# A change to a kernel

A Trainium2 kernel in raw Bass. Each change is traced through the code before it is run; then its result is given, and at the end why.

## The inputs

From the reference program:

~~~python
D_MODEL = 1024
BATCH = 1
SEQ = 256
DEPTH = 2
GRID_W = 64
NA_HEADS = 8
NA_HEAD_DIM = 64
NA_WIDTH = NA_HEADS * NA_HEAD_DIM
NA_KR_MAX = 8
NA_KW = 16
HY_WIDTH = 512
HY_SHORT = 3
HY_POS_BANDS = 16
HY_POS_DIM = 1 + 2 * HY_POS_BANDS
HY_FFN_HIDDEN = 64
HY_DECAY_TARGET = 1e-2
HY_FAST_PCT = 0.3
HY_SLOW_PCT = 1.5
HY_FILTER_SCALE = 0.03
N_BRANCHES = 2
IN_WIDTH = 3 * NA_WIDTH + 3 * HY_WIDTH + N_BRANCHES * D_MODEL
PEER_HEADS = 8
PEER_NKEYS = 128
PEER_N = PEER_NKEYS * PEER_NKEYS
PEER_DKEY = 256
PEER_TOPK = 16
PEER_CHUNK = 128
EPS = 1e-6
kernel_name = "hybrid_na_hyena_peer_encoder"
_drawn_inputs = setup_inputs
def setup_inputs(seed: int = 0) -> dict:
    key = jax.random.key(seed)
    ks = iter(jax.random.split(key, 32))
    def nrm(shape, scale):
        return jax.random.normal(next(ks), shape, jnp.float32) * scale
    return {
        "x": nrm((BATCH, SEQ, D_MODEL), 1.0),
        "norm1_g": 1.0 + nrm((DEPTH, D_MODEL), 0.02),
        "w_in": nrm((DEPTH, D_MODEL, IN_WIDTH), D_MODEL ** -0.5),
        "gate_b": nrm((DEPTH, N_BRANCHES, D_MODEL), 0.02),
        "na_q_g": 1.0 + nrm((DEPTH, NA_HEAD_DIM), 0.02),
        "na_k_g": 1.0 + nrm((DEPTH, NA_HEAD_DIM), 0.02),
        "na_rpb": nrm((DEPTH, NA_HEADS, 2 * NA_KR_MAX - 1, 2 * NA_KW - 1), 0.02),
        "hy_conv_w": nrm((DEPTH, HY_SHORT, 3 * HY_WIDTH), HY_SHORT ** -0.5),
        "hy_conv_b": nrm((DEPTH, 3 * HY_WIDTH), 0.02),
        "hy_w1": nrm((DEPTH, HY_POS_DIM, HY_FFN_HIDDEN), HY_POS_DIM ** -0.5),
        "hy_b1": nrm((DEPTH, HY_FFN_HIDDEN), 0.02),
        "hy_freq": 1.0 + nrm((DEPTH, HY_FFN_HIDDEN), 0.02),
        "hy_w2": nrm((DEPTH, HY_FFN_HIDDEN, HY_FFN_HIDDEN), HY_FFN_HIDDEN ** -0.5),
        "hy_b2": nrm((DEPTH, HY_FFN_HIDDEN), 0.02),
        "hy_w3": nrm((DEPTH, HY_FFN_HIDDEN, 2 * HY_WIDTH), HY_FILTER_SCALE * HY_FFN_HIDDEN ** -0.5),
        "hy_bias": nrm((DEPTH, HY_WIDTH), 1.0),
        "w_up_na": nrm((DEPTH, NA_WIDTH, D_MODEL), NA_WIDTH ** -0.5),
        "w_up_hy": nrm((DEPTH, HY_WIDTH, D_MODEL), HY_WIDTH ** -0.5),
        "w_out": nrm((DEPTH, D_MODEL, D_MODEL), D_MODEL ** -0.5),
        "norm2_g": 1.0 + nrm((DEPTH, D_MODEL), 0.02),
        "peer_wq": nrm((DEPTH, D_MODEL, PEER_HEADS * PEER_DKEY), D_MODEL ** -0.5),
        "peer_subkeys": nrm((DEPTH, PEER_HEADS, 2, PEER_NKEYS, PEER_DKEY // 2), (PEER_DKEY // 2) ** -0.5),
        "peer_u": nrm((DEPTH, PEER_N, D_MODEL), D_MODEL ** -0.5),
        "peer_v": nrm((DEPTH, PEER_N, D_MODEL), D_MODEL ** -0.5),
    }
def setup_inputs(seed=0):
    import zlib
    import numpy as np
    out = dict(_drawn_inputs(seed))
    spreads = {}
    factors = {'gate_b': 8.0,
     'na_q_g': 8.0,
     'na_k_g': 8.0,
     'na_rpb': 8.0,
     'hy_b1': 8.0,
     'hy_freq': 8.0,
     'hy_b2': 8.0,
     'norm2_g': 8.0,
     'peer_wq': 2.918,
     'peer_subkeys': 2.918,
     'peer_u': 3.248,
     'peer_v': 2.905}
    for name, (base, spread) in spreads.items():
        noise = np.random.default_rng([zlib.crc32(name.encode()), seed]).standard_normal(out[name].shape)
        drawn = base * np.exp(spread * noise) if base else spread * noise
        out[name] = __import__('jax').numpy.asarray(drawn.astype(out[name].dtype))
    for name, factor in factors.items():
        out[name] = (out[name] * factor).astype(out[name].dtype)
    return out
~~~

## The kernel

This version passes the check below. Parts that the changes do not touch are left out, as marked.

~~~python
import math
from contextlib import ExitStack
import numpy as np
import concourse.bass as bass
from concourse import mybir
from concourse.alu_op_type import AluOpType as ALU
P = 128
D = 1024
S = 256
DEPTH = 2
GRID_W = 64
ROWS = S // GRID_W
NH = 8
HD = 64
KR_MAX = 8
KW = 16
HW = 512
BANDS = 16
POS = 1 + 2 * BANDS
FFN = 64
PH = 8
NK = 128
TOPK = 16
EPS = 1e-6
KT = D // P
TT = S // P
RING = 4
HT = D // 2
T_QK, T_V, T_HY, T_GATE = 0, 8, 12, 24
T_UP, T_OUT, T_WQ, T_U = 40, 48, 56, 72
T_VT = T_U + NK
TILES = T_VT + NK
# ... lines 33 to 41 left out
TOK = 4
# ... lines 43 to 45 left out
C_G1, C_G2, C_GB, C_QG, C_KG, C_CW, C_CB = 0, 8, 16, 32, 33, 34, 70
N_COLS = 82
QUAD = P // 4
# ... lines 49 to 63 left out
TABLE_SCALE = 2.0 ** 12
EXPERT_SCALE = 2.0 ** 8
ROW_SCALE = 2.0 ** 6
PRODUCT_SCALE = ROW_SCALE * TABLE_SCALE
MAGIC = 1.5 * 2.0 ** 23
TWO_PI_HI = 6.28125
TWO_PI_LO = 2.0 * math.pi - TWO_PI_HI
PI_BELOW = 3.1415925
# ... lines 72 to 77 left out
class Signal:
    def __init__(self, sem, per_layer):
        self.sem, self.per_layer = sem, per_layer
    def at(self, layer, count):
        return layer * self.per_layer + count
def encoder_kernel(nc, x_in, stream, subkeys, cols, ffn_cols, w1_in, w2_in, w3_in, skip_in, rpb_in,
                   pos_in, dft_in, decay_in, spread_in, mask_in, mats_in, iota_in, out):
    ctx = ExitStack()
    with ctx:
# ... lines 87 to 90 left out
        def sig(name, per_layer):
            return Signal(sem(name), per_layer)
# ... lines 93 to 103 left out
        iota = sb("iota", [P, P])
        iota_k = sb("iota_k", [P, TOPK])
        eps_col = sb("eps_col", [P, 1])
        iota_t = sb("iota_t", [P, NK, 2], FP16)
        cols_sb = sb("cols_sb", [P, DEPTH, N_COLS])
        half_gate_b = sb("half_gate_b", [P, DEPTH, 16])
# ... lines 110 to 118 left out
        bank = [ctx.enter_context(nc.psum_tensor(f"bank{i}", [P, 512], F32)) for i in range(8)]
        identity, mean_all, by_head = mats[:, 0, :], mats[:, 1, :], mats[:, 2, :]
        experts = arena[:, :].rearrange("p (j t) -> p j t", t=S)
        def part(kb, *dims, dt=F32):
            n = int(np.prod(dims))
            v = arena[:, int(kb * 256):int(kb * 256) + n]
            if dt != F32:
                v = v.bitcast(dt)
            names = "abcd"[:len(dims)]
            if len(dims) > 1:
                sizes = {c: d for c, d in zip(names[1:], dims[1:])}
                v = v.rearrange(f"p ({' '.join(names)}) -> p {' '.join(names)}", **sizes)
            return v
# ... lines 132 to 135 left out
        raw_hi = [None, halves("raw_hi1", 49), halves("raw_hi2", 8)]
        raw_lo = [None, halves("raw_lo1", 24), halves("raw_lo2", 16)]
# ... lines 138 to 144 left out
        qk_n = part(24, 8, S)
        v_tok = part(32, TT, HW)
        prod = part(36, TT, 2, HW)
# ... lines 148 to 154 stand in the diff
        w2 = part(73.25, FFN)
        ffn_col = part(73.5, 4)
        bias = part(77, TT, NH, S)
        scores = part(93, 2, TT, S)
        probs = part(97, 2, TT, S)
        qk_tmp = part(93, 3, S)
        spread = part(97, 2, P)
        even_part = part(69, 2, HW)
        probs_T = part(101, 2, TT, S)
        dft = part(105, 4, TT, P)
        decay = part(113, TT, HW)
        skip = part(74, HW)
        mask = part(117, S)
        pos = part(118, TT, P)
# ... lines 169 to 183 left out
        top_s = part(120, 2 * PH, TOPK)
        top_i = part(121, 2 * PH, TOPK, dt=U32)
        top_if = part(122, PH, 2, TOPK)
        place_f = part(123, PH * TOPK)
        best_i = part(123.5, PH, TOPK, dt=U32)
        rank = part(124, 2, PH * TOPK, dt=U32)
        rank_f = part(125, 2, PH * TOPK)
        best_all = part(126, TT, PH * TOPK)
        expd = part(127, TT, PH * TOPK)
        slots = norm_tmp[:, :, :].rearrange("p a b -> p (a b)").rearrange("p (t c s) -> p t c s", t=TT, c=3)
        keys_ps = bank[4][:, 0:NK]
        iota_ps = bank[4][:, NK:NK + TOPK]
        index_ps = bank[4][:, S:2 * S].rearrange("p (h s k) -> p h s k", s=2, k=TOPK)
        second_ps = bank[5][:, 0:PH * TOPK].rearrange("p (h k) -> p h k", k=TOPK)
# ... lines 198 to 203 stand in the diff
        attn_ps = [bank[7][:, 0:S]] * (NH // 2 - 1) + [bank[2][:, S:2 * S]]
        delta = [bank[2], bank[3], bank[4], bank[5]]
        def last_turned(tt, b):
# ... lines 207 to 217 left out
        iota_in_sbuf = sem("iota_in_sbuf")
        mats_loaded = sem("mats_loaded")
        x_loaded = [sem(f"x_loaded{b}") for b in range(KT // 2)]
        net_in = sig("net_in", 16 * 4)
# ... lines 222 to 236 left out
        tile_done = sig("tile_done", TILES)
# ... lines 238 to 241 left out
        gate_bias_ready = sem("gate_bias_ready")
# ... lines 243 to 249 left out
        h_made = sig("h_made", KT)
        h_hi_ready = sig("h_hi_ready", KT)
        h_ready = sig("h_ready", KT)
        ffn_done = sig("ffn_done", 2)
        arg_ready = sig("arg_ready", 2)
        sin_done = sig("sin_done", 2)
        tile_copied = sig("tile_copied", 36)
        q2_ready = sig("q2_ready", 2 * PH)
        v_ready = sig("v_ready", 2)
# ... lines 259 to 262 left out
        v_scale_ready = sig("v_scale_ready", 1)
# ... lines 264 to 274 left out
        probs_ready = sig("probs_ready", NH)
        pT_done = sig("pT_done", NH)
# ... lines 277 to 323 left out
        def _(sp):
# ... lines 325 to 334 left out
            def layer_loads(l):
# ... lines 336 to 338 left out
                def offsets(r):
                    qt, p0 = r // 2, (r % 2) * GRID_W
# ... lines 341 to 411 left out
        def _(pool):
# ... lines 413 to 417 left out
            def head_bias(l, h):
                if h == 0:
                    pool.wait_ge(tables_in.sem, tables_in.at(l, tables_in.per_layer))
                pool.tensor_tensor(bias[:, :, h, :], bias[:, :, h, :],
                                   mask.unsqueeze(1).to_broadcast([P, TT, S]), ALU.add).then_inc(bias_ready.sem, 1)
# ... lines 423 to 440 left out
        def _(act):
            steps = [0]
            def high_wait(l, i, tile):
                slot = ring_full[tile % RING]
                act.wait_ge(slot.sem, slot.at(l, i * 16 + 16 * (tile // RING + 1)))
                if tile >= RING:
                    act.wait_ge(tile_done.sem, tile_done.at(l, i * RING + (tile + 1 - RING)))
                elif l:
                    act.wait_ge(tile_done.sem, tile_done.at(l - 1, TILES + tile + 1 - RING))
# ... lines 450 to 467 left out
            act.dma_start(cols_sb[:, :, :], cols).then_inc(cols_in, 16)
            def act_layer(l):
                n_split = [0]
                col = cols_sb[:, l, :]
# ... lines 472 to 476 left out
                def link(ins):
                    steps[0] += 1
                    ins.then_inc(act_chain, 1)
                    act.wait_ge(act_chain, steps[0])
# ... lines 481 to 484 left out
                def tile_wait(tile):
                    act.wait_ge(tile_done.sem, tile_done.at(l, tile + 1))
                def split_behind(tile):
                    assert n_split[0] == tile + RING
                    split_next()
                def raw_high(n, k, src):
                    gain = (C_G1, C_G2)[n - 1]
                    nc.scalar.activation(raw_hi[n][:, k, :], src, ACT.Copy,
                                         scale=col[:, gain + k:gain + k + 1]).then_inc(raw_hi_ready.sem, 1)
# ... lines 494 to 522 left out
                def norm_high(n, pairs):
                    for b in pairs:
                        act.wait_ge(h_made.sem, h_made.at(l, (n - 1) * (KT // 2) + b + 1))
                        nc.scalar.activation(act_hi[:, 2 * b:2 * b + 2, :].rearrange("p a t -> p (a t)"),
                                             h_ps[b % 2][:, :], ACT.Copy).then_inc(h_hi_ready.sem, 1)
# ... lines 528 to 559 left out
                for m in range(8):
# ... lines 561 to 563 left out
                    nc.scalar.activation(qk_raw[:, m, :], bank[m % 4][:, 0:S], ACT.Copy, scale=1.0 / PRODUCT_SCALE)
                    nc.scalar.activation(qk_sq[:, m, :], bank[m % 4][:, 0:S], ACT.Square, scale=1.0 / PRODUCT_SCALE
                                         ).then_inc(tile_copied.sem, 1)
                    split_behind(T_QK + m)
                    if 4 <= m <= 6:
                        norm_high(1, ((0,), (1, 2), (3,))[m - 4])
                def hyena_in(n):
                    if l == 0 and n == 0:
# ... lines 572 to 578 stand in the diff
                    act.wait_ge(arg_ready.sem, arg_ready.at(l, n))
# ... lines 580 to 614 stand in the diff
                    act.wait_ge(scores_ready.sem, scores_ready.at(l, h + 1))
                    for qt in range(TT):
                        last = nc.scalar.activation(probs[:, h % 2, qt, :], scores[:, h % 2, qt, :], ACT.Exp,
                                                    bias=soft[:, h % 2, 0, qt:qt + 1],
                                                    accum_out=soft[:, h % 2, 1, qt:qt + 1])
                        if qt == 0:
                            link(last)
                    last.then_inc(exp_done.sem, 1)
                def keep_even(ri):
                    act.wait_ge(zf_done.sem, zf_done.at(l, 2 * ri + 1))
                    nc.scalar.activation(z_even[:, ri, :], bank[4 + 2 * ri][:, :], ACT.Copy
                                         ).then_inc(z_even_kept.sem, 1)
                load_table(ACT.Exp)
                hyena_in(10)
                head_exp(0)
                hyena_in(11)
                head_exp(1)
                if l == 0:
                    act.wait_ge(gate_bias_ready, 1)
                for h in range(NH):
                    gate(2 * h)
                    act.wait_ge(pT_done.sem, pT_done.at(l, h + 1))
                    nc.scalar.activation(probs_T[:, h % 2, :, :], bank[6][:, :].rearrange(
                        "p (k q) -> p k q", k=TT), ACT.Copy).then_inc(pT_ready.sem, 1)
# ... lines 639 to 656 left out
                def mixed_high(ct):
                    act.wait_ge(mixed_made.sem, mixed_made.at(l, ct + 1))
                    nc.scalar.activation(act_hi[:, 4 + ct, :].rearrange("p (t e) -> p e t", e=TT),
                                         bank[4 + ct][:, 0:S].rearrange("p (e t) -> p e t", e=TT), ACT.Copy,
                                         scale=ROW_SCALE).then_inc(mixed_hi_ready.sem, 1)
# ... lines 662 to 689 left out
                for n in range(8):
                    tt, g = n // 4, n % 4
                    act.wait_ge(score_done.sem, score_done.at(l, n + 1))
                    nc.scalar.activation(s_all[:, tt, g * 512:(g + 1) * 512], bank[4 + g][:, :], ACT.Copy,
                                         scale=1.0 / PRODUCT_SCALE).then_inc(score_copied.sem, 1)
                def gelu(i, n, to=None):
                    act.wait_ge(tile_done.sem, tile_done.at(l, i * RING + (T_U + n + 1)))
# ... lines 697 to 705 left out
                def expert_high(i, n):
                    nc.scalar.activation(e_hi[:, n % RING, :], experts[:, bass.ds(i * RING + n, 1), :].rearrange(
                        "p a t -> p (a t)"), ACT.Copy).then_inc(e_hi_ready.sem, 1)
                def late_gelu(i, n, to=fresh):
                    act.wait_ge(tile_done.sem, tile_done.at(l, i * RING + (T_U + ROUTED + n + 1)))
# ... lines 711 to 713 left out
                    nc.scalar.activation(to[n % 2], bank[n % 2][:, 0:S], ACT.Gelu_apprx_tanh,
                                         scale=1.0 / PRODUCT_SCALE).then_inc(gelu_done.sem, 1)
# ... lines 716 to 721 left out
                nc.scalar.activation(expd[:, :, :], expd[:, :, :], ACT.Exp).then_inc(expd_ready.sem, 1)
# ... lines 723 to 738 left out
                def v_parts(i, n):
                    act.wait_ge(tile_done.sem, tile_done.at(l, i * RING + (T_VT + n + 1)))
# ... lines 741 to 752 left out
            def sum_copy(l, half, tt):
                if half and l == DEPTH - 1:
                    act.wait_ge(early_sum.sem, early_sum.at(l, 1))
                elif half:
                    act.wait_ge(tile_done.sem, tile_done.at(l, TILES))
                else:
                    act.wait_ge(v_sum.sem, v_sum.at(l, 1))
                nc.scalar.activation(v_out[:, 2 * half + tt, :], bank[4 + 2 * half + tt][:, :], ACT.Copy,
                                     scale=1.0 / (EXPERT_SCALE * TABLE_SCALE)).then_inc(sum_by_act.sem, 1)
# ... lines 762 to 765 left out
            act.wait_ge(tile_done.sem, tile_done.at(DEPTH - 1, TILES))
            for j in range(2):
                nc.scalar.activation(v_out[:, 3, j * S:(j + 1) * S], bank[7][:, j * S:(j + 1) * S], ACT.Copy,
                                     scale=1.0 / (EXPERT_SCALE * TABLE_SCALE)).then_inc(sum_by_act.sem, 1)
        @block.vector
        def _(dve):
# ... lines 772 to 789 left out
            def dve_layer(l):
                col = cols_sb[:, min(l, DEPTH - 1), :]
                def link(ins):
                    count[0] += 1
                    ins.then_inc(dve_chain, 1)
                    dve.wait_ge(dve_chain, count[0])
# ... lines 796 to 818 left out
                def make_h(n, b):
                    gain = (C_G1, C_G2)[n - 1]
                    if b >= 2:
                        dve.wait_ge(h_ready.sem, h_ready.at(l, (n - 1) * (KT // 2) + b - 1))
# ... lines 823 to 826 left out
                    ins.then_inc(h_made.sem, 1)
                def h_low(n, b):
                    dve.wait_ge(h_hi_ready.sem, h_hi_ready.at(l, (n - 1) * (KT // 2) + b + 1))
                    two = slice(2 * b, 2 * b + 2)
                    V.tensor_tensor(act_lo[:, two, :].rearrange("p a t -> p (a t)"), h_ps[b % 2][:, :],
                                    act_hi[:, two, :].rearrange("p a t -> p (a t)"),
                                    ALU.subtract).then_inc(h_ready.sem, 1)
                def normalised(n, between):
                    make_h(n, 0)
                    make_h(n, 1)
                    between(0)
                    h_low(n, 0)
                    make_h(n, 2)
                    between(1)
                    h_low(n, 1)
                    make_h(n, 3)
                    between(2)
                    h_low(n, 2)
                    between(3)
                    h_low(n, 3)
                def attention_parts(p):
                    dve.wait_ge(pv_done.sem, pv_done.at(l, p + 1))
                    link(V.tensor_scalar(attn_hi[:, p, :], attn_ps[p], 1.0 / TABLE_SCALE, None, ALU.mult))
                    V.scalar_tensor_tensor(attn_lo[:, p, :], attn_ps[p], 1.0 / TABLE_SCALE, attn_hi[:, p, :],
# ... lines 851 to 863 stand in the diff
                    V.tensor_scalar(v_out[:, 1, :], bank[5][:, :], 1.0 / (EXPERT_SCALE * TABLE_SCALE), None, ALU.mult
                                    ).then_inc(sum_by_dve.sem, 1)
                def x_pair(b):
                    return xT[:, 2 * b:2 * b + 2, :].rearrange("p a t -> p (a t)")
                def add_delta(b, dst):
                    dve.wait_ge(delta_done.sem, delta_done.at(l - 1, b + 1))
                    V.tensor_tensor(dst, delta[b][:, :], x_pair(b), ALU.add).then_inc(x_summed.sem, 1)
# ... lines 871 to 875 left out
                if l == DEPTH:
# ... lines 877 to 879 left out
                    for tt in range(TT):
                        for b in (2, 3):
# ... lines 882 to 886 left out
                            V.tensor_tensor(dst, last_turned(tt, b), dst, ALU.add).then_inc(x_summed.sem, 1)
# ... lines 888 to 915 left out
                V.tensor_tensor(norm_tmp[:, 1, :], norm_tmp[:, 0, :], norm_tmp[:, 1, :], ALU.add
# ... lines 917 to 920 left out
                low_part(l, 0, VECTOR_HEAD - 1)
                link(V.reciprocal(v_rms[:, 1, :], v_rms[:, 0, :]))
                link(V.scalar_tensor_tensor(v_tmp_ps, v_ms_ps, EPS, v_rms[:, 1, :], ALU.add, ALU.mult))
# ... lines 924 to 933 stand in the diff
                                           ALU.mult, ALU.add).then_inc(taps_added.sem, 1)
                def normalise_qk(n):
                    dve.wait_ge(spread_done.sem, spread_done.at(l, n + 1))
                    gain = C_QG if n < 2 else C_KG
                    V.scalar_tensor_tensor(qk_n[:, 2 * n:2 * n + 2, :].rearrange("p a t -> p (a t)"),
# ... lines 939 to 952 stand in the diff
                                ).then_inc(qk_var_ready.sem, 1)
                dve.wait_ge(qk_root.sem, qk_root.at(l, 1))
# ... lines 955 to 969 stand in the diff
                                ).then_inc(dft_lo_ready.sem, 1)
                conv(2)
                conv(3)
                for n in range(4):
# ... lines 974 to 976 left out
                    if n == 0:
                        link(ins)
                        ins = V.tensor_tensor(filters[0:1, 0, 0, :], filters[0:1, 0, 0, :],
                                              skip[0:1, :], ALU.add)
# ... lines 981 to 986 left out
                conv(4)
                conv(5)
                for ri in range(2):
                    dve.wait_ge(even_kept.sem, even_kept.at(l, ri + 1))
                    dve.wait_ge(spec_done.sem, spec_done.at(l, 2 * ri + 2))
                    even, odd = even_part[:, ri, :], bank[5 + 2 * ri][:, :]
# ... lines 993 to 998 stand in the diff
                    link(V.scalar_tensor_tensor(scores[:, h % 2, :, :],
                                                bank[4 + h % 2][:, :].rearrange("p (a t) -> p a t", a=TT),
                                                HD ** -0.5, bias[:, :, h, :], ALU.mult, ALU.add))
                    V.tensor_reduce(soft[:, h % 2, 0, :], scores[:, h % 2, :, :], AX, ALU.max, negate=True
                                    ).then_inc(scores_ready.sem, 1)
                def normalise_probs(h):
                    dve.wait_ge(exp_done.sem, exp_done.at(l, h + 1))
                    link(V.reciprocal(soft[:, h % 2, 2, :], soft[:, h % 2, 1, :]))
                    for qt in range(TT):
                        ins = V.tensor_scalar(probs[:, h % 2, qt, :], probs[:, h % 2, qt, :],
                                              soft[:, h % 2, 2, qt:qt + 1], None, ALU.mult)
                        if qt == 0:
                            link(ins)
                    ins.then_inc(probs_ready.sem, 1)
                conv(6)
                conv(7)
                head_scores(0)
                head_scores(1)
                conv(8)
                conv(9)
                conv(10)
# ... lines 1020 to 1068 left out
                def up_product(m):
                    if m % 2:
                        dve.wait_ge(tile_done.sem, tile_done.at(l, T_UP + m // 2 + 1))
                    else:
                        dve.wait_ge(up_half.sem, up_half.at(l, m // 2 + 1))
                def gated_attention(m):
                    up_product(m)
                    V.scalar_tensor_tensor(merged[:, m, :], gates[:, m, :], 1.0, bank[m % 4][:, 0:S],
                                           ALU.add, ALU.mult).then_inc(up_used.sem, 1)
                def gated_sum(m):
# ... lines 1079 to 1082 left out
                    V.tensor_tensor(top, top, merged[:, m, :], ALU.add).then_inc(merged_sum.sem, 1)
# ... lines 1084 to 1129 left out
                for m in range(8):
                    dve.wait_ge(tile_done.sem, tile_done.at(l, T_OUT + m + 1))
# ... lines 1132 to 1141 left out
                def scale_queries(w, s):
                    dve.wait_ge(tile_done.sem, tile_done.at(l, w * RING + (T_WQ + s + 1)))
# ... lines 1144 to 1257 left out
                def weight_experts(i, n):
                    dve.wait_ge(g_done.sem, g_done.at(l, i * RING + (n + 1)))
                    dve.wait_ge(late_stored.sem, late_stored.at(l, i * RING + 1))
                    tokens = bass.ds(i * (RING * TOK) + n * TOK, TOK)
# ... lines 1262 to 1301 left out
        def _(pe):
            T = nc.tensor
            def pe_layer(l):
# ... lines 1305 to 1320 left out
                def contract(out_, i, tile, wait=None, parts=(act_hi, act_lo)):
                    hi, lo = parts
                    high_ready(i, tile)
                    for k in range(KT):
                        if wait is not None:
                            wait(k)
                        for moving in (hi, lo):
                            T.matmul(out_, weights(w_hi, tile, k), moving[:, k, :], start=(k == 0 and moving is hi),
                                     stop=False, skip_group_check=True)
                    parts_ready(i, tile)
                    for k in range(KT):
                        ins = T.matmul(out_, weights(w_lo, tile, k), hi[:, k, :], start=False, stop=(k == KT - 1),
                                       skip_group_check=True)
                    return ins
                def trunk_part(n):
                    def wait(k):
                        pe.wait_ge(raw_ready.sem, raw_ready.at(l, (n - 1) * KT + k + 1))
                    return wait
# ... lines 1339 to 1347 stand in the diff
                        if l:
                            pe.wait_ge(x_kept.sem, x_kept.at(l - 1, 4))
                        for tt in range(TT):
                            T.matmul(v_ms_ps[:, tt:tt + 1], norm_tmp[:, 1, tt * P:(tt + 1) * P],
                                     mean_all[:, 0:1], start=True, stop=True, skip_group_check=True)
                    T.matmul(bank[4][:, 0:S], mean_all, norm_tmp[:, 1, :], start=True, stop=True,
# ... lines 1354 to 1356 left out
                def spread_scales():
                    for i in range(2):
                        for j in range(4):
                            rows = slice(j * QUAD, (j + 1) * QUAD)
# ... lines 1361 to 1364 left out
                def first_parts(tile, half, high):
                    if l or half:
                        (high_ready if high else parts_ready)(0, tile)
                    else:
                        pe.wait_ge((head_hi if high else head_lo)[tile], 1)
# ... lines 1370 to 1380 left out
                def first_second_halves():
# ... lines 1382 to 1400 left out
                    for tile in range(HEAD):
                        for k in ks[2:]:
                            ins = row_parts(tile, w_hi, raw_lo[1], k, raw_ready)
                        ins.then_inc(tile_done.sem, 1)
                def first_low_rows(tile, half):
# ... lines 1406 to 1409 left out
                    if half:
                        ins.then_inc(tile_done.sem, 1)
# ... lines 1412 to 1430 left out
                for m in range(HEAD, 8):
                    if m < 4 and l:
                        pe.wait_ge(x_kept.sem, x_kept.at(l - 1, m - 1))
                    if m == 7:
                        pe.wait_ge(net_in.sem, net_in.at(l, net_in.per_layer))
# ... lines 1436 to 1481 stand in the diff
                for n in range(4):
                    sd, e = n // TT, n % TT
# ... lines 1484 to 1490 stand in the diff
                    T.matmul(out_, dft_lo[:, ri, e, :], hi, start=False, stop=False)
                    return T.matmul(out_, dft_hi[:, ri, e, :], lo, start=False, stop=True)
# ... lines 1493 to 1497 left out
                def head_pair(p):
                    if p:
                        pe.wait_ge(scores_ready.sem, scores_ready.at(l, 2 * p))
                    for qt in range(TT):
                        for j in range(2):
                            rows = slice(j * HD, (j + 1) * HD)
                            ins = T.matmul(bank[4 + j][:, qt * S:(qt + 1) * S], qk_n[rows, p, qt * P:(qt + 1) * P],
# ... lines 1505 to 1515 stand in the diff
                    pe.wait_ge(z_ready.sem, z_ready.at(l, 1))
                    pe.wait_ge(scores_ready.sem, scores_ready.at(l, NH))
                    for tt in range(TT):
                        for ct in range(4):
                            ins = T.transpose(bank[4 + tt][:, ct * P:(ct + 1) * P],
# ... lines 1521 to 1526 left out
                for h in range(NH):
                    project(T_GATE + 2 * h, 20 + 2 * h)
                    pe.wait_ge(probs_ready.sem, probs_ready.at(l, h + 1))
# ... lines 1530 to 1535 left out
                    ins.then_inc(pT_done.sem, 1)
# ... lines 1537 to 1556 left out
                def up(n, wait=None):
                    for j in (0, 1):
                        m = 2 * n + j
                        if m < 4:
                            pe.wait_ge(tile_copied.sem, tile_copied.at(l, 36))
# ... lines 1562 to 1564 left out
                        for k in range(4):
                            if wait is not None:
                                wait(k)
                            first, parts = (0, (attn_hi, attn_lo)) if n < 4 else (4, (act_hi, act_lo))
                            ins = product(bank[m % 4][:, 0:S], T_UP + n, 4 * j + k, first + k, k == 0, k == 3,
                                          parts)
                        ins.then_inc((up_half, tile_done)[j].sem, 1)
# ... lines 1572 to 1588 left out
                for k in range(4):
                    pe.wait_ge(hyena_ready.sem, hyena_ready.at(l, k + 1))
                    for j in (0, 1):
                        ins = product(bank[(8 + j) % 4][:, 0:S], T_UP + 4, 4 * j + k, 4 + k, k == 0, k == 3)
                        if k == 3:
                            ins.then_inc((up_half, tile_done)[j].sem, 1)
# ... lines 1595 to 1614 left out
                ins.then_inc(tile_done.sem, 1)
                for m in range(1, 8):
# ... lines 1617 to 1624 left out
                    ins.then_inc(tile_done.sem, 1)
                def query_tile(w, s, wait=None):
                    contract(bank[s % 4][:, 0:S], w, T_WQ + s, wait, (raw_hi[2], raw_lo[2])
                             ).then_inc(tile_done.sem, 1)
# ... lines 1629 to 1648 left out
                def u_tile(i, s, first):
                    if first + s >= 4:
                        pe.wait_ge(gelu_done.sem, gelu_done.at(l, i * RING + (first + s - 3)))
                    contract(bank[s % 4][:, 0:S], i, T_U + first + s).then_inc(tile_done.sem, 1)
                def late_tile(i, n):
                    pe.wait_ge(gelu_done.sem, gelu_done.at(l, i * RING + (ROUTED + n - (3 if n < EDGE else 1))))
                    contract(bank[n % 2][:, 0:S], i, T_U + ROUTED + n).then_inc(tile_done.sem, 1)
# ... lines 1656 to 1709 left out
            def v_half(n, half, first, last):
                slot, columns = n % RING, slice(half * HT, (half + 1) * HT)
                for tt in range(TT):
                    tokens = slice(tt * P, (tt + 1) * P)
# ... lines 1714 to 1755 left out
def constants():
# ... lines 1757 to 1760 left out
    pos = np.concatenate([t, np.cos(f * w), -np.sin(f * w)], axis=-1).astype(f32)
# ... lines 1762 to 1783 left out
    iota = np.tile(np.arange(P, dtype=f32), (P, 1))
# ... lines 1785 to 1842 left out
~~~

## The check

Each version is built for the chip and then run in the instruction-level simulator with its race detector on. The run must end, and the outputs must be finite and agree with the reference within bounds. A version can fail by a data race, a semaphore race, a deadlock, NaN or inf, wrong values, a read of memory that it has not written, or a refusal by the build. The simulator fills memory that was never written with NaN and refuses most reads of bytes that still belong to an earlier tile.

## Change 1, to the kernel above

~~~diff
--- before.py
+++ after.py
@@ -148,7 +148,7 @@
         z_even = part(44, 2, HW)
         u = part(49, 12, S)
         gates = part(61, 16, S)
-        h1, h2, arg, turns = part(61, P), part(62, P), part(63, P), part(64, P)
+        h1, h2, arg = part(61, P), part(62, P), part(63, P)
         w3 = part(65, 2, HW)
         w3_sd = part(69, 2, HW)
         w1 = part(73, FFN)
@@ -198,6 +198,7 @@
         second_of_ps = bank[5][:, P:2 * P]
         weight_ps = bank[4][:, S:S + WEIGHT_PARTS * P]
         v_out = part(8, 4, 512)
+        net_ps, turns = bank[5][:, 0:P], bank[5][:, P:2 * P]
         ms_ps, rms_ps = bank[4][:, 0:S], bank[4][:, S:2 * S]
         v_ms_ps, v_tmp_ps = bank[5][:, 0:TT], bank[5][:, TT:2 * TT]
         h_ps = [bank[6], bank[7]]
@@ -572,7 +573,7 @@
                         act.wait_ge(taps_scaled, 1)
                     tile_wait(T_HY + n)
                     middle, shift = C_CW + 3 * n + 1, C_CB + n
-                    nc.scalar.activation(u[:, n, :], bank[n % 4][:, 0:S], ACT.Identity, scale=col[:, middle:middle + 1],
+                    nc.scalar.activation(u[:, n, :], bank[(n + 2) % 4][:, 0:S], ACT.Identity, scale=col[:, middle:middle + 1],
                                          bias=col[:, shift:shift + 1]).then_inc(tile_copied.sem, 1)
                     split_behind(T_HY + n)
                 def sine(n, dst):
@@ -580,35 +581,37 @@
                     nc.scalar.activation(dst, arg, ACT.Sin).then_inc(sin_done.sem, 1)
                 split_behind(T_V)
                 split_behind(T_V + 1)
+                split_behind(T_V + 2)
                 act.wait_ge(qk_var_ready.sem, qk_var_ready.at(l, 1))
                 root(qk_tmp, rms_ps, P, qk_root.sem)
                 sine(1, h1)
-                split_behind(T_V + 2)
                 split_behind(T_V + 3)
                 act.wait_ge(v_scale_ready.sem, v_scale_ready.at(l, 1))
                 for tt in range(TT):
-                    nc.scalar.activation(v_tok[:, tt, :], bank[6 + tt][:, :], ACT.Copy,
+                    nc.scalar.activation(v_tok[:, tt, :], bank[tt][:, :], ACT.Copy,
                                          scale=v_rms[:, 2, tt:tt + 1]).then_inc(v_ready.sem, 1)
+                for n in range(2):
+                    hyena_in(n)
                 sine(2, h2)
                 act.wait_ge(table_in.sem, table_in.at(l, table_in.per_layer))
                 nc.scalar.activation(dft_hi, dft[:, 0:2, :, :], ACT.Copy).then_inc(dft_hi_ready.sem, 1)
-                for n in range(4):
+                for n in range(2, 5):
                     hyena_in(n)
                 for n in range(4):
                     act.wait_ge(filters_ready.sem, filters_ready.at(l, n + 1))
                     nc.scalar.activation(filters_hi[:, n, :], filters[:, n // TT, n % TT, :], ACT.Copy
                                          ).then_inc(filters_hi_ready.sem, 1)
-                for n in range(4, 7):
+                for n in range(5, 8):
                     hyena_in(n)
                 for ri in range(2):
                     act.wait_ge(spec_done.sem, spec_done.at(l, 2 * ri + 1))
                     nc.scalar.activation(even_part[:, ri, :], bank[4 + 2 * ri][:, :], ACT.Copy
                                          ).then_inc(even_kept.sem, 1)
-                for n in range(7, 10):
+                for n in range(8, 10):
                     hyena_in(n)
                 def gate(m):
                     tile_wait(T_GATE + m)
-                    nc.scalar.activation(gates[:, m, :], bank[m % 4][:, 0:S], ACT.Tanh, scale=0.5 / PRODUCT_SCALE,
+                    nc.scalar.activation(gates[:, m, :], bank[(m + 2) % 4][:, 0:S], ACT.Tanh, scale=0.5 / PRODUCT_SCALE,
                                          bias=half_gate_b[:, l, m:m + 1]).then_inc(tile_copied.sem, 1)
                     split_behind(T_GATE + m)
                 def head_exp(h):
@@ -851,13 +854,13 @@
                                            ALU.mult, ALU.subtract).then_inc(attn_ready.sem, 1)
                 def sine_argument(n, b):
                     dve.wait_ge(ffn_done.sem, ffn_done.at(l, n))
-                    link(V.tensor_scalar(arg, bank[5][:, 0:P], ffn_col[:, b:b + 1], ffn_col[:, 1:2],
+                    link(V.tensor_scalar(arg, net_ps, ffn_col[:, b:b + 1], ffn_col[:, 1:2],
                                          ALU.add, ALU.mult))
                     link(V.tensor_scalar(turns, arg, 1.0 / (2.0 * math.pi), MAGIC, ALU.mult, ALU.add))
                     link(V.tensor_scalar(turns, turns, MAGIC, None, ALU.subtract))
                     link(V.scalar_tensor_tensor(arg, turns, -TWO_PI_HI, arg, ALU.mult, ALU.add))
-                    link(V.scalar_tensor_tensor(arg, turns, -TWO_PI_LO, arg, ALU.mult, ALU.add))
-                    V.tensor_scalar(arg, arg, PI_BELOW, -PI_BELOW, ALU.min, ALU.max
+                    link(V.scalar_tensor_tensor(turns, turns, -TWO_PI_LO, arg, ALU.mult, ALU.add))
+                    V.tensor_scalar(arg, turns, PI_BELOW, -PI_BELOW, ALU.min, ALU.max
                                     ).then_inc(arg_ready.sem, 1)
                 def sum_copy():
                     dve.wait_ge(v_sum.sem, v_sum.at(l - 1, 1))
@@ -924,10 +927,14 @@
                 link(V.scalar_tensor_tensor(v_tmp_ps, v_tmp_ps, -0.5, v_rms[:, 1, :], ALU.mult, ALU.mult))
                 V.scalar_tensor_tensor(v_rms[:, 2, :], v_tmp_ps, 1.5, v_rms[:, 1, :], ALU.add, ALU.mult
                                        ).then_inc(v_scale_ready.sem, 1)
-                normalised(1, lambda s: None)
+                def first_sine(s):
+                    if s == 1:
+                        dve.wait_ge(net_in.sem, net_in.at(l, net_in.per_layer))
+                        sine_argument(1, 0)
+                normalised(1, first_sine)
                 def conv(n):
                     dve.wait_ge(tile_copied.sem, tile_copied.at(l, 8 + n + 1))
-                    w, rows = C_CW + 3 * n, bank[n % 4]
+                    w, rows = C_CW + 3 * n, bank[(n + 2) % 4]
                     link(V.scalar_tensor_tensor(u[:, n, 1:S], rows[:, 0:S - 1], col[:, w:w + 1], u[:, n, 1:S],
                                                 ALU.mult, ALU.add))
                     V.scalar_tensor_tensor(u[:, n, 0:S - 1], rows[:, 1:S], col[:, w + 2:w + 3], u[:, n, 0:S - 1],
@@ -939,14 +946,6 @@
                                            qk_raw[:, 2 * n:2 * n + 2, :].rearrange("p a t -> p (a t)"),
                                            col[:, gain:gain + 1], bank[4 + n][:, :], ALU.mult, ALU.mult
                                            ).then_inc(qk_ready.sem, 1)
-                if l == 0:
-                    dve.wait_ge(iota_in_sbuf, 16)
-                    V.tensor_copy(iota_k[:, :], iota[:, 0:TOPK])
-                    V.tensor_copy(iota_t[:, :, :], iota[:, :].unsqueeze(2).to_broadcast([P, NK, 2]))
-                    V.tensor_scalar(half_gate_b[:, :, :], cols_sb[:, :, C_GB:C_GB + 16], 0.5, None, ALU.mult
-                                    ).then_inc(gate_bias_ready, 1)
-                dve.wait_ge(net_in.sem, net_in.at(l, net_in.per_layer))
-                sine_argument(1, 0)
                 dve.wait_ge(ss_done.sem, ss_done.at(l, 1))
                 link(V.tensor_tensor(rms_ps, ms_ps, norm_tmp[:, 2, :], ALU.mult))
                 V.tensor_tensor(rms_ps, rms_ps, norm_tmp[:, 2, :], ALU.mult
@@ -955,15 +954,15 @@
                 link(refine(qk_tmp, rms_ps, ms_ps, ms_ps, P))
                 V.tensor_tensor(qk_tmp[:, 2, :], ms_ps, norm_tmp[:, 2, :], ALU.mult
                                 ).then_inc(qk_scale_ready.sem, 1)
-                dve.wait_ge(sin_done.sem, sin_done.at(l, 1))
-                sine_argument(2, 2)
                 dve.wait_ge(taps_in.sem, taps_in.at(l, taps_in.per_layer))
                 V.tensor_tensor(w3_sd[:, 0, :], w3[:, 0, :], w3[:, 1, :], ALU.add)
                 V.tensor_tensor(w3_sd[:, 1, :], w3[:, 0, :], w3[:, 1, :], ALU.subtract
                                 ).then_inc(w3_ready.sem, 1)
+                dve.wait_ge(sin_done.sem, sin_done.at(l, 1))
+                sine_argument(2, 2)
+                conv(0)
                 for n in range(4):
                     normalise_qk(n)
-                conv(0)
                 conv(1)
                 dve.wait_ge(dft_hi_ready.sem, dft_hi_ready.at(l, 1))
                 V.tensor_tensor(dft_lo, dft[:, 0:2, :, :], dft_hi.bitcast(F32), ALU.subtract
@@ -993,6 +992,12 @@
                     V.tensor_tensor(spectrum[:, ri, 0, :], even, odd, ALU.add)
                     first, second = (odd, even) if ri else (even, odd)
                     V.tensor_tensor(spectrum[:, ri, 1, :], first, second, ALU.subtract).then_inc(spec_ready.sem, 1)
+                if l == 0:
+                    dve.wait_ge(iota_in_sbuf, 16)
+                    V.tensor_copy(iota_k[:, :], iota[:, 0:TOPK])
+                    V.tensor_copy(iota_t[:, :, :], iota[:, :].unsqueeze(2).to_broadcast([P, NK, 2]))
+                    V.tensor_scalar(half_gate_b[:, :, :], cols_sb[:, :, C_GB:C_GB + 16], 0.5, None, ALU.mult
+                                    ).then_inc(gate_bias_ready, 1)
                 def head_scores(h):
                     dve.wait_ge(scores_done.sem, scores_done.at(l, h + 1))
                     dve.wait_ge(bias_ready.sem, bias_ready.at(l, h + 1))
@@ -1339,9 +1344,14 @@
                 def project(tile, m, wait=None, parts=(act_hi, act_lo)):
                     if 12 <= m < 24:
                         pe.wait_ge(taps_added.sem, taps_added.at(l, m - 11))
+                    elif 10 <= m < 12:
+                        pe.wait_ge(v_ready.sem, v_ready.at(l, m - 9))
+                    elif 8 <= m < 10:
+                        pe.wait_ge(tile_copied.sem, tile_copied.at(l, m - 1))
                     elif m >= 4:
                         pe.wait_ge(tile_copied.sem, tile_copied.at(l, m - 3))
-                    contract(bank[m % 4][:, 0:S], 0, tile, wait=wait, parts=parts).then_inc(tile_done.sem, 1)
+                    at = bank[(m if m < 8 else m + 2) % 4][:, 0:S]
+                    contract(at, 0, tile, wait=wait, parts=parts).then_inc(tile_done.sem, 1)
                 def mean_square(n):
                     pe.wait_ge(sum_ready.sem, sum_ready.at(l, n))
                     if n == 1:
@@ -1436,46 +1446,46 @@
                     project(T_QK + m, m, first_mean if m == 4 else None, raw_parts(1))
                 pe.wait_ge(v_scale_ready.sem, v_scale_ready.at(l, 1))
                 for e in range(TT):
-                    ins = T.matmul(bank[5][e * FFN:(e + 1) * FFN, 0:P], w1[0:POS, :], pos[0:POS, e, :],
+                    ins = T.matmul(net_ps[e * FFN:(e + 1) * FFN, :], w1[0:POS, :], pos[0:POS, e, :],
                                    start=True, stop=True)
                 ins.then_inc(ffn_done.sem, 1)
+                pe.wait_ge(tile_copied.sem, tile_copied.at(l, 6))
                 for n in range(4):
-                    if n == 1:
+                    if n == 3:
                         pe.wait_ge(tile_copied.sem, tile_copied.at(l, 8))
+                        pe.wait_ge(h_made.sem, h_made.at(l, KT // 2))
                         for i in range(2):
                             for j in range(4):
                                 ins = T.matmul(bank[4][j * QUAD:(j + 1) * QUAD, 0:S], head_columns(i),
                                                qk_sq[:, 2 * j + i, :], start=(i == 0), stop=(i == 1))
                         ins.then_inc(ss_done.sem, 1)
-                    if n == 0:
-                        pe.wait_ge(h_ready.sem, h_ready.at(l, KT // 2))
                     parts_ready(0, T_V + n)
                     for half in range(2):
                         k, columns = 2 * n + half, slice(half * HT, (half + 1) * HT)
                         high, low = (w_[:, (T_V + n) % RING, columns] for w_ in (w_hi, w_lo))
                         for tt in range(TT):
                             tokens = slice(tt * P, (tt + 1) * P)
-                            T.matmul(bank[6 + tt][:, :], raw_hi[1][:, k, tokens], high, start=(k == 0), stop=False)
-                            T.matmul(bank[6 + tt][:, :], raw_hi[1][:, k, tokens], low, start=False, stop=False)
-                            ins = T.matmul(bank[6 + tt][:, :], raw_lo[1][:, k, tokens], high, start=False,
+                            T.matmul(bank[tt][:, :], raw_hi[1][:, k, tokens], high, start=(k == 0), stop=False)
+                            T.matmul(bank[tt][:, :], raw_hi[1][:, k, tokens], low, start=False, stop=False)
+                            ins = T.matmul(bank[tt][:, :], raw_lo[1][:, k, tokens], high, start=False,
                                            stop=(k == KT - 1))
                     ins.then_inc(tile_done.sem, 1)
-                    if n == 3:
-                        pe.wait_ge(arg_ready.sem, arg_ready.at(l, 1))
-                        pe.wait_ge(sin_done.sem, sin_done.at(l, 1))
-                        for e in range(TT):
-                            rows = slice(e * FFN, (e + 1) * FFN)
-                            ins = T.matmul(bank[5][rows, 0:P], w2[rows, :], h1[rows, :], start=True, stop=True)
-                        ins.then_inc(ffn_done.sem, 1)
+                pe.wait_ge(h_ready.sem, h_ready.at(l, KT // 2))
                 project(T_HY, 8)
                 project(T_HY + 1, 9)
+                pe.wait_ge(arg_ready.sem, arg_ready.at(l, 1))
+                pe.wait_ge(sin_done.sem, sin_done.at(l, 1))
+                for e in range(TT):
+                    rows = slice(e * FFN, (e + 1) * FFN)
+                    ins = T.matmul(net_ps[rows, :], w2[rows, :], h1[rows, :], start=True, stop=True)
+                ins.then_inc(ffn_done.sem, 1)
+                project(T_HY + 2, 10)
                 pe.wait_ge(qk_scale_ready.sem, qk_scale_ready.at(l, 1))
                 pe.wait_ge(arg_ready.sem, arg_ready.at(l, 2))
-                pe.wait_ge(v_ready.sem, v_ready.at(l, 2))
                 pe.wait_ge(taps_in.sem, taps_in.at(l, taps_in.per_layer))
                 spread_scales()
-                project(T_HY + 2, 10)
-                project(T_HY + 3, 11)
+                for n in range(3, 5):
+                    project(T_HY + n, 8 + n)
                 pe.wait_ge(sin_done.sem, sin_done.at(l, 2))
                 pe.wait_ge(w3_ready.sem, w3_ready.at(l, 1))
                 pe.wait_ge(qk_ready.sem, qk_ready.at(l, 4))
@@ -1484,7 +1494,7 @@
                     rows = slice(e * FFN, (e + 1) * FFN)
                     T.matmul(bank[4 + n][:, :], h2[rows, :], w3_sd[rows, sd, :], start=True, stop=True
                              ).then_inc(taps_done.sem, 1)
-                for n in range(4, 7):
+                for n in range(5, 8):
                     project(T_HY + n, 8 + n)
                 def transformed(out_, ri, e, hi, lo):
                     T.matmul(out_, dft_hi[:, ri, e, :], hi, start=True, stop=False)
@@ -1505,11 +1515,10 @@
                                            qk_n[rows, 4 + p, :], start=True, stop=True)
                             if qt:
                                 ins.then_inc(scores_done.sem, 1)
-                project(T_HY + 7, 15)
                 project(T_HY + 8, 16)
+                project(T_HY + 9, 17)
                 pe.wait_ge(spec_ready.sem, spec_ready.at(l, 2))
                 head_pair(0)
-                project(T_HY + 9, 17)
                 project(T_HY + 10, 18)
                 project(T_HY + 11, 19)
                 def turn_mixed():
~~~

### Trace

1. Hunks in order.
 - `turns` leaves SBUF (kb 64). `net_ps, turns = bank[5][:, 0:P], bank[5][:, P:2 * P]` is added.
 - ACT: `hyena_in` and `gate` read `bank[(m + 2) % 4]`. V copies read `bank[tt]`. `split_behind(T_V + 2)` goes ahead of the root. Hyena batches become 0-1, 2-4, 5-7, 8-9.
 - DVE `sine_argument`: `turns` in PSUM; the last reduction writes `turns`.
 - DVE: first sine inside `normalised`, `conv` bank index, iota/`half_gate_b` block moved after the spectrum, `w3_sd` before the second sine, `conv(0)` before `normalise_qk`.
 - PE: `project` waits and bank, V in banks 0 and 1, ss matmul at n == 3, second net matmul after project 9, `v_ready` wait dropped before `spread_scales`, project order.

2. Are the new PSUM operands legal? `V.scalar_tensor_tensor(arg, turns, -TWO_PI_HI, arg, ...)` has one PSUM tensor and one SBUF tensor; the next writes PSUM from the same pair. The Trainium skill's PSUM page allows VectorE one PSUM tensor input and fp32 writes. `tensor_scalar` forms have one tensor. All run on 128 partitions in fp32, so the MAGIC rounding is kept. The final clamp now reads `turns`, just written with the reduced value under a `link`. The arithmetic is the same.

3. Who else touches bank 5 around the sines? `v_ms_ps`/`v_tmp_ps` are at columns 0 to 3. PE waits `v_scale_ready` before the first net matmul, after DVE's last read of them. During sine 1, PE runs V (banks 0, 1) and ss (bank 4). The second net matmul waits `arg_ready.at(l, 1)`, so no PE write meets DVE in bank 5. `spread_scales` waits `arg_ready.at(l, 2)`. Between the sines, DVE waits `sin_done` 1, which follows `arg_ready` 1, so `arg` and `turns` are free. Bank 5 closes.

4. Project banks by hand. m=8 goes to bank 2, 9 to 3, 10 to 0, 11 to 1, 12 to 2, 19 to 1, 20 to 2, 35 to 1.
 Readers: hyena n is m=8+n, (10+n)%4 = (n+2)%4. Gate g is m=20+g, (22+g)%4 = (g+2)%4. `conv` matches.
 Waits: m=8 on `tile_copied` 7 (qk 6, bank 2), m=9 on 8 (qk 7, bank 3). m=10 and 11 on `v_ready` 1 and 2 (banks 0, 1). m=12 on `taps_added` 1, which is conv(0) on bank 2. m=23 on `taps_added` 12. m=24 on `tile_copied` 21, which is 8+12+1, gate 0 on bank 2. Each wait names the previous occupant.

5. V in banks 0 and 1. The last qk users are m=4 and m=5; `tile_copied.at(l, 6)` is met after both Square reads. ACT is reading banks 2 and 3 for m=6, 7. The V copy has no direct tile wait: `split_behind(T_V + 3)` splits tile 15, and `high_wait` asks `tile_done` 15+1-4 = 12, so V tile 11 is done. The part of `split_next` that calls it is left out; that call order is unchanged. V reads the raw parts, which the qk projects consumed earlier, so dropping the `h_ready` wait there removes nothing V needs.

6. Does the dropped `h_ready` expose banks 6, 7 or `act_hi`? `pe.wait_ge(h_ready.sem, h_ready.at(l, KT // 2))` now stands before `project(T_HY, 8)`, the first printed use of `act_hi`/`act_lo` here, and before `spread_scales`, the next writer of the upper banks. The ss matmul in bank 4 waits `h_made` 4; the remaining `h_low` reads banks 6 and 7 only. The dropped `v_ready` protected banks 6 and 7 from spreading over V, and V is no longer there.

7. Can the sine inside `normalised` hang? It stands after make_h(2), so `h_made` is 3. ACT m=4 needs `h_made` 1; m=5 needs 2 and 3; m=6 needs 4. DVE waits `ffn_done` 1, so PE must finish qk tile 7: `tile_copied` 4 and split tile 7, made by `split_behind(3)`. ACT passes m=3 without `h_made`. PE proceeds, DVE resumes, h_low(1) and make_h(3) follow, and ACT m=6 gets its fourth. No cycle.

8. The next chain. ACT splits tiles 12 to 14; tile 14 needs `tile_done` 11, V n=2. PE reaches that without the root. At n=3 PE needs `tile_copied` 8 and `h_made` 4, both available. ss, `qk_var_ready`, root, sine(1) follow. PE projects 8 and 9 with tiles 12, 13, then ffn 2. DVE does `w3_sd`, waits `sin_done` 1 and forms argument 2. ACT copies V, then hyena 0 and 1 (PE projects 8, 9 done) and sine 2.

9. `conv(0)` before `normalise_qk`: it needs `tile_copied` 9, hyena 0, ready. `normalise_qk` needs `spread_done`; PE spreads after project 10, which needs only `v_ready` 1 and tile 14. Project 12 needs conv(0) and tile 16 from hyena 0. The taps matmuls wait `qk_ready` 4. Projects 13, 14, 15 need conv 1, 2, 3; those need hyena 1, 2, 3, all before ACT waits on `filters_ready`. Closed.

10. Late part. conv(4), conv(5) precede `even_kept` on DVE and need hyena 4 and 5, both before ACT's even copy. Projects 16 and 17 need `taps_added` 5 and 6, and tiles 20, 21 from hyena 4, 5. ACT's hyena 8, 9 come before its head work. DVE conv 6, 7 then feed projects 18, 19, whose tiles 22 and 23 come from hyena 6 and 7. `head_scores(0)` needs head_pair(0), after project 17. No cycle.

11. Split assertion: `n_split[0] == tile + RING` sees T_V to T_V+3, then T_HY+0 upward. Still consecutive.

12. SBUF overlays. `u` (kb 49) lies on `raw_hi[1]`; hyena 0 waits its tile, which PE finishes after V. `qk_n` (kb 24) lies on `raw_lo[1]`; its writes follow `spread_done`, after V. `w3_sd` is written after `qk_root`, with `taps_in` waited on.

13. Moved setup block: ACT waits `gate_bias_ready` after head_exp(1), and DVE posts it before head_scores(0). The printed lines show no earlier reader of `half_gate_b`.

14. `attn_ps` for the last pair is bank 2's upper half. Formerly gate 14 (m=34) was in bank 2; now gate 12 (m=32) is. ACT reads gate 12 before the pT copy of head 6, so the pT copies that the last pair's product consumes come after it. The PV lines are left out, but bank 2 is now free sooner. `up` into banks 0 to 3 waits `tile_copied` 36.

15. Weighing: counts, banks and waits agree in every traced place, and no cycle was found. The riskiest new access is `turns` in bank 5 beside the net matmuls; `pe.wait_ge(arg_ready.sem, arg_ready.at(l, 1))` closes it. The remaining doubt is in omitted lines. The forecast is a pass.

Verdict before the run: it passes the check (chance of passing: 86 in 100).

### Result

The version passed the check.

## Why change 1 passed

A near version was refused by the build:

~~~text
AssertionError: scalar_tensor_tensor: in0 and in1 cannot both be in PSUM; an instruction reads at most one non-scalar input from PSUM (copy one to SBUF first)
  line 937, in dve_layer: normalised(1, first_sine)
  line 846, in normalised: between(1)
  line 936, in first_sine: sine_argument(1, 0)
  line 864, in sine_argument: link(V.scalar_tensor_tensor(arg, turns, -TWO_PI_HI, arg, ALU.mult, ALU.add))
~~~

From that version to this one (the hunks that bear on the fault; 6 others are left out):

~~~diff
--- before.py
+++ after.py
@@ -149,5 +149,5 @@
         u = part(49, 12, S)
         gates = part(61, 16, S)
-        h1, h2 = part(61, P), part(62, P)
+        h1, h2, arg = part(61, P), part(62, P), part(63, P)
         w3 = part(65, 2, HW)
         w3_sd = part(69, 2, HW)
@@ -200,5 +199,5 @@
         weight_ps = bank[4][:, S:S + WEIGHT_PARTS * P]
         v_out = part(8, 4, 512)
-        net_ps, arg, turns = bank[3][:, S:S + P], bank[2][:, S:S + P], bank[2][:, S + P:2 * S]
+        net_ps, turns = bank[5][:, 0:P], bank[5][:, P:2 * P]
         ms_ps, rms_ps = bank[4][:, 0:S], bank[4][:, S:2 * S]
         v_ms_ps, v_tmp_ps = bank[5][:, 0:TT], bank[5][:, TT:2 * TT]
@@ -863,6 +860,6 @@
                     link(V.tensor_scalar(turns, turns, MAGIC, None, ALU.subtract))
                     link(V.scalar_tensor_tensor(arg, turns, -TWO_PI_HI, arg, ALU.mult, ALU.add))
-                    link(V.scalar_tensor_tensor(arg, turns, -TWO_PI_LO, arg, ALU.mult, ALU.add))
-                    V.tensor_scalar(arg, arg, PI_BELOW, -PI_BELOW, ALU.min, ALU.max
+                    link(V.scalar_tensor_tensor(turns, turns, -TWO_PI_LO, arg, ALU.mult, ALU.add))
+                    V.tensor_scalar(arg, turns, PI_BELOW, -PI_BELOW, ALU.min, ALU.max
                                     ).then_inc(arg_ready.sem, 1)
                 def sum_copy():
~~~

The riskiest edit moves `turns` into PSUM, `bank[5][:, P:2 * P]`. It holds because `arg` stays in SBUF: `h1, h2, arg = part(61, P), part(62, P), part(63, P)`. Every `scalar_tensor_tensor` in `sine_argument` therefore has one PSUM tensor, `turns`, and one SBUF tensor, `arg`. The last reduction writes `turns` and the clamp, with a single tensor input, writes SBUF `arg` for the sine.

In the near version the line `net_ps, arg, turns = ...` put `arg` and `turns` both in `bank[2]`, and the builder stopped at `link(V.scalar_tensor_tensor(arg, turns, -TWO_PI_HI, arg, ALU.mult, ALU.add))` with "in0 and in1 cannot both be in PSUM". The blamed line also stands here, protected by the SBUF `arg`. The deciding rule comes from the message. The Trainium skill's PSUM page agrees: a VectorE instruction may take one tensor input from PSUM, and a second is read as zeros with no error. The build check thus stops what would be silent on the chip (not run).

Sharing bank 5 with the net matmuls is kept in order by `pe.wait_ge(v_scale_ready.sem, v_scale_ready.at(l, 1))` before the first and `pe.wait_ge(arg_ready.sem, arg_ready.at(l, 1))` before the second, where the `sin_done` wait beside it also follows `arg_ready` 1, and by `dve.wait_ge(ffn_done.sem, ffn_done.at(l, n))` before each argument reads `net_ps`; removing any of them is not run.

The trace in hindsight. The forecast was right. Step 2 decided it: it counted one PSUM tensor and one SBUF tensor per instruction, which is what the near version lacked. Step 3 closed the bank 5 sharing. One detail of step 3 was false, without harm: ss cannot run while DVE forms the first argument, because it waits `h_made` 4, which `make_h(n, 3)` posts only after that argument. Only V can overlap it, and ss is in bank 4 in any case. Recounted: m=24 waits `tile_copied` 21 = 8 + 12 + 1; tile 15 waits `tile_done` 12, V n=3; `h_made` is 3 when `first_sine` acts, at `s == 1`. Step 5 leaned on the left-out `split_next`, steps 6 and 12 on left-out layout and spread lines, and step 14 on the left-out PV lines. The run settles those doubts for the simulator: no cycle, no race, no overlay fault in them. It settles nothing about the chip.

To carry over. When a change moves a Vector scratch operand into PSUM, list both tensor inputs of each instruction that reads it and check that at most one is in PSUM; then check which waits keep the matmuls off that bank.
